# A change to a kernel

A Trainium2 kernel in Tile. Each change is traced through the code before it is run; then its result is given, and at the end why.

## The inputs

From the reference program:

~~~python
D_MODEL = 1024
BATCH = 1
SEQ = 2048
DEPTH = 1
DEC_BATCH = 1
DEC_SEQ = 32
PAST_LEN = 256
CHUNK = 64
BAND_CHUNKS = 8
A_WINDOW = BAND_CHUNKS * CHUNK
N_HEADS_A = 8
HEAD_DIM_A = 64
WIDTH_A = N_HEADS_A * HEAD_DIM_A
REL_CLIP = 256
N_HEADS_B = 4
KEY_DIM_B = 64
VAL_DIM_B = 128
WIDTH_BK = N_HEADS_B * KEY_DIM_B
WIDTH_BV = N_HEADS_B * VAL_DIM_B
GATE_RANK = 16
GATE_TAU = 16.0
GLA_BLOCK = 16
N_MEM = 256
N_HEADS_MEM = 4
HEAD_DIM_MEM = D_MODEL // N_HEADS_MEM
D_FF = -(-(8 * D_MODEL) // (3 * 256)) * 256
MIX_WIDTH = WIDTH_A + WIDTH_BV
IN_SIZES = (WIDTH_A, WIDTH_A, WIDTH_A, WIDTH_BK, WIDTH_BK, WIDTH_BV, GATE_RANK, WIDTH_BV)
IN_OFFSETS = tuple(int(v) for v in np.cumsum(IN_SIZES)[:-1])
IN_WIDTH = sum(IN_SIZES)
EPS = 1e-6
kernel_name = "hybrid_chunkband_gla_stream_step"
_drawn_inputs = setup_inputs
def setup_inputs(seed: int = 0) -> dict:
    key = jax.random.key(seed)
    ks = iter(jax.random.split(key, 40))
    nrm = lambda shape, scale: jax.random.normal(next(ks), shape, jnp.float32) * scale
    gain = lambda shape: 1.0 + nrm(shape, 0.05)
    a_keep = min(A_WINDOW, PAST_LEN)
    L = DEPTH
    return {
        "x_prompt": nrm((BATCH, SEQ, D_MODEL), 1.0),
        "x_sample": nrm((DEC_BATCH, DEC_SEQ, D_MODEL), 1.0),
        "mem_prompt": nrm((BATCH, N_MEM, D_MODEL), 1.0),
        "cache_a_k": nrm((L, DEC_BATCH, a_keep, N_HEADS_A, HEAD_DIM_A), 1.0),
        "cache_a_v": nrm((L, DEC_BATCH, a_keep, N_HEADS_A, HEAD_DIM_A), 1.0),
        "state_gla": nrm((L, DEC_BATCH, N_HEADS_B, KEY_DIM_B, VAL_DIM_B), 1.0),
        "cache_mem_k": nrm((L, DEC_BATCH, N_MEM, N_HEADS_MEM, HEAD_DIM_MEM), 1.0),
        "cache_mem_v": nrm((L, DEC_BATCH, N_MEM, N_HEADS_MEM, HEAD_DIM_MEM), 1.0),
        "g_pre_mix": gain((L, D_MODEL)),
        "w_in": nrm((L, D_MODEL, IN_WIDTH), D_MODEL ** -0.5),
        "rel_bias": nrm((L, N_HEADS_A, 2 * REL_CLIP + 1), 0.2),
        "w_alpha2": nrm((L, GATE_RANK, WIDTH_BK), GATE_RANK ** -0.5),
        "b_alpha": nrm((L, WIDTH_BK), 0.1),
        "g_gla_out": gain((L, WIDTH_BV)),
        "w_o": nrm((L, MIX_WIDTH, D_MODEL), MIX_WIDTH ** -0.5),
        "g_post_mix": gain((L, D_MODEL)),
        "g_pre_mem": gain((L, D_MODEL)),
        "g_mem": gain((L, D_MODEL)),
        "w_mq": nrm((L, D_MODEL, D_MODEL), D_MODEL ** -0.5),
        "w_mk": nrm((L, D_MODEL, D_MODEL), D_MODEL ** -0.5),
        "w_mv": nrm((L, D_MODEL, D_MODEL), D_MODEL ** -0.5),
        "w_mo": nrm((L, D_MODEL, D_MODEL), D_MODEL ** -0.5),
        "g_post_mem": gain((L, D_MODEL)),
        "g_pre_ffn": gain((L, D_MODEL)),
        "w_ffn_gate": nrm((L, D_MODEL, D_FF), D_MODEL ** -0.5),
        "w_ffn_up": nrm((L, D_MODEL, D_FF), D_MODEL ** -0.5),
        "w_ffn_down": nrm((L, D_FF, D_MODEL), D_FF ** -0.5),
        "g_post_ffn": gain((L, D_MODEL)),
    }
def setup_inputs(seed=0):
    import zlib
    import numpy as np
    out = dict(_drawn_inputs(seed))
    spreads = {}
    factors = {}
    for name, (base, spread) in spreads.items():
        noise = np.random.default_rng([zlib.crc32(name.encode()), seed]).standard_normal(out[name].shape)
        drawn = base * np.exp(spread * noise) if base else spread * noise
        out[name] = __import__('jax').numpy.asarray(drawn.astype(out[name].dtype))
    for name, factor in factors.items():
        out[name] = (out[name] * factor).astype(out[name].dtype)
    return out
~~~

## The kernel

This version passes the check below. Parts that the changes do not touch are left out, as marked.

~~~python
from contextlib import ExitStack
from functools import partial
import concourse.bass as bass
import concourse.tile as tile
from concourse import mybir
from concourse._compat import with_exitstack
F32 = mybir.dt.float32
F32R = mybir.dt.float32r
AF = mybir.ActivationFunctionType
ALU = mybir.AluOpType
AX = mybir.AxisListType
PSUM = bass.MemoryType.PSUM
DRAM = bass.MemoryType.DRAM
P = 128
D = 1024
KT = D // P
TP = 2048
TS = 32
# ... lines 19 to 21 left out
NMEM = 256
# ... lines 23 to 38 left out
def encoder_step(ctx, tc, ins, outs):
    nc = tc.nc
    PE, ACT, DVE, POOL, SP = nc.tensor, nc.scalar, nc.vector, nc.gpsimd, nc.sync
    ACT.preload_act_table_set("natural_log_exp_and_others")
    cpool = ctx.enter_context(tc.tile_pool(name="cpool", bufs=1))
    wph = ctx.enter_context(ExitStack())
    wp = wph.enter_context(tc.tile_pool(name="wpool", bufs=4))
    dpool = ctx.enter_context(tc.tile_pool(name="dpool", bufs=1, space=DRAM))
    RW = dict(reuse_waits="tile")
    PRI = 4000
    QLEAD = 0.5
    ident = cpool.tile([P, P], F32, name="ident")
    with tc.high_priority(offset=2 * PRI):
        SP.dma_start(ident, ins["c_ident"])
# ... lines 53 to 57 left out
    def load_gain(gname):
        gt = cpool.tile([P, KT], F32, name=gname)
# ... lines 60 to 63 left out
    def split(hi, lo, src, lo_eng=None):
        ACT.copy(hi, src)
        if lo_eng is None:
# ... lines 67 to 69 left out
    def rstd_of(pool, ps_ap, n, count, name, bufs=2):
# ... lines 71 to 74 left out
    def norm_fm(pool, pspool, xs, n, name, tag="dense", rbufs=2):
        acc = pool.tile([P, n], F32, tag="nacc", name=name + "_acc")
        for k in range(KT):
# ... lines 78 to 83 left out
        ps = pspool.tile([P, 512], F32, tag=tag, name=name + "_ps")
        PE.matmul(ps[:, :n], lhsT=ones, rhs=acc, start=True, stop=True)
        return rstd_of(pool, ps[:, :n], n, D, name + "_r", rbufs)
    def apply_split(pool, xs, g, r, n, dst, name):
        for k in range(KT):
            hf = pool.tile([P, n], F32, tag="hf", name=f"{name}_hf{k}")
            DVE.scalar_tensor_tensor(out=hf, in0=xs[k], scalar=g[:, k : k + 1], in1=r, op0=ALU.mult, op1=ALU.mult)
            hi, lo = dst[k]
            split(hi, lo, hf, POOL)
# ... lines 93 to 107 stand in the diff
            hi, lo = w_piece(wp, v, f"{name}_{k0}", lo_eng)
            res += [(hi[:, k], lo[:, k]) for k in range(kk)]
        return res
    def mm3(ps, parts, first=True, last=True, skip=False):
        seq = []
        for (lh, ll), (rh, rl) in parts:
            seq += [(lh, rh), (lh, rl), (ll, rh)]
        for i, (a, b) in enumerate(seq):
            PE.matmul(ps, lhsT=a, rhs=b, start=first and i == 0, stop=last and i == len(seq) - 1, skip_group_check=skip)
    def weave(*lists, lead=1.0):
        todo = [((i + 0.5) / len(items) * (1.0 if li else lead), li, i, it) for li, items in enumerate(lists) for i, it in enumerate(items)]
        return [it for *_, it in sorted(todo, key=lambda x: x[:3])]
    BLK = [(0, 512), (512, 512), (1024, 512), (1536, 544)]
# ... lines 121 to 128 left out
    glow = [dpool.tile([16, n], F32, name=f"glow{b}") for b, (_, n) in enumerate(BLK)]
    vrd = [[dpool.tile([n, 256], F32, name=f"vrd{b}_{c}") for c in range(4)] for b, (_, n) in enumerate(BLK)]
# ... lines 131 to 142 left out
    def pieces(blocks, t0, t1):
        res = []
        for b, (s, n) in enumerate(blocks):
            lo, hi = max(t0, s), min(t1, s + n)
            if lo < hi:
                res.append((b, lo - s, hi - s, lo - t0))
        return res
    win = ins["w_in"][0]
    with ExitStack() as ph:
        lp = ph.enter_context(tc.tile_pool(name="al", bufs=2))
        kp = ph.enter_context(tc.tile_pool(name="ac", bufs=1))
        up = ph.enter_context(tc.tile_pool(name="au", bufs=3))
        gp = ph.enter_context(tc.tile_pool(name="ag", bufs=1))
        mp = ph.enter_context(tc.tile_pool(name="am", bufs=10))
        sp = ph.enter_context(tc.tile_pool(name="as", bufs=2))
        xp = ph.enter_context(tc.tile_pool(name="ax", bufs=5))
        pb = ph.enter_context(tc.tile_pool(name="apb", bufs=2, space=PSUM))
        pq = ph.enter_context(tc.tile_pool(name="apq", bufs=1, space=PSUM))
        po_ = ph.enter_context(tc.tile_pool(name="apo", bufs=1, space=PSUM))
        pd = ph.enter_context(tc.tile_pool(name="apd", bufs=2, space=PSUM))
        pm = ph.enter_context(tc.tile_pool(name="apm", bufs=2, space=PSUM))
        def xtile(name):
            return xp.tile([P, 1088], F32, tag="xw", name=name)
        def norm_tile(src, tn, g, x_dst, h_dst, name, t_in=None, t_out=None, dst=None):
            xt = xtile(name + "_xt")[:, :D] if t_in is None else t_in
            with tc.high_priority(offset=0 if t_in is None else 2 * PRI):
                SP.dma_start(xt[:tn], src)
            xT = (xtile(name + "_xT") if t_out is None else t_out)[:, : KT * tn].rearrange("p (k n) -> p k n", k=KT)
            for hh in range(2):
                pst = pm.tile([P, 4, P], F32, tag="gla", name=f"{name}_ps{hh}") if dst is None else pb.tile([P, 4, P], F32, tag="band", name=f"{name}_ps{hh}")
                for j in range(4):
                    PE.transpose(pst[:, j, :tn], xt[:tn, (hh * 4 + j) * P : (hh * 4 + j + 1) * P], ident[:tn, :tn])
                (ACT.copy if hh else DVE.tensor_copy)(xT[:, hh * 4 : hh * 4 + 4], pst[:, :, :tn])
            if x_dst is not None:
                SP.dma_start(x_dst.rearrange("(k p) n -> p k n", p=P), xT)
            sq = xt[:, : KT * tn].rearrange("p (k n) -> p k n", k=KT)
            ACT.activation(sq, xT, AF.Square)
            ps = pm.tile([P, 512], F32, tag="gla", name=name + "_n")
            if dst is None:
# ... lines 182 to 184 left out
                PE.matmul(ps[:, :tn], lhsT=ones, rhs=sq[:, 0], start=True, stop=True)
            else:
                for k in range(KT):
                    PE.matmul(ps[:, :tn], lhsT=ones, rhs=sq[:, k], start=k == 0, stop=k == KT - 1)
            r = rstd_of(sp, ps[:, :tn], tn, D, name + "_r", 1)
            if dst is None:
                for k in range(KT):
                    DVE.scalar_tensor_tensor(out=xT[:, k], in0=xT[:, k], scalar=g[:, k : k + 1], in1=r, op0=ALU.mult, op1=ALU.mult)
                SP.dma_start(h_dst.rearrange("(k p) n -> p k n", p=P), xT)
            else:
                for k in range(KT):
                    DVE.scalar_tensor_tensor(out=sq[:, k], in0=xT[:, k], scalar=g[:, k : k + 1], in1=r, op0=ALU.mult, op1=ALU.mult)
                    split(dst[k][:, 0], dst[k][:, 1], sq[:, k], POOL)
        def first_block():
            load_gain("g_pre_mix")
            mv = [mp.tile([P, 2, 544], F32R, tag="mov", name=f"mv0_{k}") for k in range(KT)]
            for t in range(BLK[0][1] // P):
                if t < 2:
                    t_in = gp.tile([P, 9 * P], F32, tag="W", name=f"x0_{t}", bufs=2)[:, :D]
                    t_out = lp.tile([P, 2 * 640], F32, tag="nb", name=f"h0_{t}")
                else:
                    t_in, t_out = xtile(f"x0_{t}")[:, :D], xtile(f"h0_{t}")
                tt = slice(t * P, (t + 1) * P)
                norm_tile(ins["x_prompt"][0, tt, :], P, gains["g_pre_mix"], x0d[0][:, tt], None, f"h0_{t}", t_in, t_out, [m[:, :, tt] for m in mv])
            return mv
        def make_h(b):
            s, n = BLK[b]
            items = []
            t = 0
            while t < n:
                g0 = s + t
                tn = P if g0 < TP else TS
                src = ins["x_prompt"][0, g0 : g0 + tn, :] if g0 < TP else ins["x_sample"][0]
                items.append(partial(norm_tile, src, tn, gains["g_pre_mix"], x0d[b][:, t : t + tn], hd[b][:, t : t + tn], f"h{b}_{t}"))
                t += tn
            return items
        def load_mov(src, n, name, order=range(KT)):
            mv = {}
            for k in order:
                raw = sp.tile([P, 544], F32, tag="hr", name=f"{name}_r{k}")[:, :n]
                SP.dma_start(raw, src[k * P : (k + 1) * P, :])
                m_ = mp.tile([P, 2, 544], F32R, tag="mov", name=f"{name}_{k}")
                split(m_[:, 0, :n], m_[:, 1, :n], raw)
                mv[k] = m_
            return mv
        def split_k(ks, kraw):
            for e in range(2):
                own, oth = slice(e * 64, e * 64 + 64), slice(64 - e * 64, 128 - e * 64)
                ACT.copy(ks[own, e], kraw[own])
                DVE.tensor_tensor(out=ks[oth, e], in0=kraw[own], in1=ks[own, e].bitcast(F32), op=ALU.subtract)
        def proj(b, mv):
# ... lines 236 to 238 left out
            def fm(col, mw, dst, sc, name):
                w = load_w(wp, win, col, mw, name)
                st = sp.tile([P, 544], F32, tag="st", name=name + "_st")
                c0 = 0
                for ci, cn in enumerate(chunks):
                    ps = pd.tile([P, 512], F32, tag="dense", name=f"{name}_ps{ci}")
                    mm3(ps[:mw, :cn], [(w[k], (mv[k][:, 0, c0 : c0 + cn], mv[k][:, 1, c0 : c0 + cn])) for k in range(KT)])
                    if sc is None:
                        DVE.tensor_copy(st[:mw, c0 : c0 + cn], ps[:mw, :cn])
                    else:
                        ACT.mul(st[:mw, c0 : c0 + cn], ps[:mw, :cn], sc)
                    c0 += cn
                if dst is not None:
                    SP.dma_start(dst, st[:mw, :n])
                return st
            def k_out(st, cc):
                for j in range(5):
# ... lines 256 to 280 stand in the diff
                kst = sp.tile([P, 2, 544], F32R, tag="kst", name=f"ks{b}_{c}", bufs=1)
                split_k(kst[:, :, :n], st[:, :n])
                SP.dma_start(kad[b][c], kst[:, :, :n].bitcast(F32))
                if last:
                    k_out(st, c * P)
            items = []
            for half in range(2):
                for c in (2 * half, 2 * half + 1):
# ... lines 289 to 300 stand in the diff
        at_p = [kp.tile([P, P], F32, name=f"at{h}") for h in range(HB)]
        for h in range(HB):
            POOL.memset(at_p[h][64:128, 0:64], 0.0)
        wal = kp.tile([32, 256], F32, name="wal")
        ggla = kp.tile([P, 512], F32, name="ggla")
        anti = up.tile([P, P], F32, tag="prt", bufs=2, name="anti")
        def bias_rows():
# ... lines 308 to 314 left out
        def bias_head(h):
# ... lines 316 to 320 left out
            for j in range(2):
                ps = pb.tile([P, 512], F32, tag="band", name=f"flp{h}_{j}")
                PE.matmul(ps[:, :320], lhsT=anti, rhs=fl[:, j * 320 : j * 320 + 320], start=True, stop=True)
# ... lines 324 to 351 left out
        def split_q(qraw, n, name):
            qd = lp.tile([P, 2, 256], F32R, tag="qd", name=name)
            ql = lp.tile([P, 256], F32R, tag="ql", name=name + "_l")
            for e in range(2):
                own, oth = slice(e * 64, e * 64 + 64), slice(64 - e * 64, 128 - e * 64)
                ACT.copy(qd[own, e, :n], qraw[own, :n])
                ACT.copy(qd[oth, e, :n], qraw[own, :n])
                DVE.tensor_tensor(out=ql[own, :n], in0=qraw[own, :n], in1=qd[own, e, :n].bitcast(F32), op=ALU.subtract)
            return qd, ql
        def scores(ps_out, qd, ql, ks, e, q0, nq, k0, ncol):
            own = slice(e * 64, e * 64 + 64)
            PE.matmul(ps_out, lhsT=qd[:, e, q0 : q0 + nq], rhs=ks[:, e, k0 : k0 + ncol], start=True, stop=False)
            PE.matmul(ps_out, lhsT=ql[own, q0 : q0 + nq], rhs=ks[own, e, k0 : k0 + ncol], start=False, stop=True)
# ... lines 365 to 371 stand in the diff
            v = lp.tile([P, 6, P], F32, tag="v", name=f"v{t0}_{c}")
            for b, lo, hi, off in pieces(BLK, tk0 * P, (t0 + 2) * P):
                SP.dma_start(ks[:, :, off : off + hi - lo].bitcast(F32), kad[b][c][:, :, lo:hi])
                SP.dma_start(v[:, off // P : (off + hi - lo) // P, :], vad[b][c // 2][lo:hi, (c % 2) * P : (c % 2) * P + P].rearrange("(j p) d -> p j d", p=P))
            if t0 % 4 == 0:
                nb = lp.tile([P, 2, 640], F32, tag="nb", name=f"nb{t0}_{c}")
                SP.dma_start(nb, nbd[2 * c : 2 * c + 2].rearrange("h p j -> p h j"))
# ... lines 379 to 385 stand in the diff
                nkt = t - f0 + 1
                ncol = nkt * P
                k0 = (f0 - tk0) * P
                b0 = 640 - ncol
                po = po_.tile([P, 512], F32, tag="po", name=f"po{t}_{c}")
                for e in range(2):
# ... lines 392 to 395 left out
                    for j in range(nh):
                        ps = pb.tile([P, 512], F32, tag="band", name=f"s{t}_{h}_{j}")
                        scores(ps[:, :w], qd, ql, ks, e, tt * P, P, k0 + j * w, w)
                        halves.append(ps[:, :w])
# ... lines 400 to 402 left out
                    while j0 < nkt:
                        cnt = min(3, nkt - j0)
                        ptp = pq.tile([P, 4, P], F32, tag="pt", name=f"pt{t}_{h}_{j0}")
                        for j in range(cnt):
                            PE.transpose(ptp[:, j, :], pr[:, (j0 + j) * P : (j0 + j + 1) * P], ident)
                        ACT.copy(prt[:, j0 : j0 + cnt, :], ptp[:, :cnt, :])
                        j0 += cnt
                    for j in range(nkt):
                        PE.matmul(po[e * 64 : e * 64 + 64, :P], lhsT=v[:, k0 // P + j, e * 64 : e * 64 + 64], rhs=prt[:, j, :], start=j == 0, stop=j == nkt - 1)
                DVE.tensor_copy(osb[:, tt * P : (tt + 1) * P], po[:, :P])
            (b, lo, hi, _), = pieces(BLK, t0 * P, t0 * P + 256)
            SP.dma_start(od[b][c * P : (c + 1) * P, lo:hi], osb)
        def band_sample(c):
# ... lines 416 to 422 stand in the diff
            SP.dma_start(kc, ins["cache_a_k"][0, 0].rearrange("(j p) h d -> p j (h d)", p=P)[:, :, c * P : (c + 1) * P])
            pst = pq.tile([P, 4, P], F32, tag="pt", name=f"kcp_{c}")
            for j in range(2):
                PE.transpose(pst[:, j, :], kc[:, j, :], ident)
            split_k(ks[:, :, :NMEM].rearrange("p e (a b) -> p e a b", a=2), pst[:, 0:2, :])
            SP.dma_start(ks[:, :, NMEM:NK].bitcast(F32), kad[bl][c][:, :, n0 : n0 + TS])
            v = lp.tile([P, 6, P], F32, tag="v", name=f"sv_{c}")
            SP.dma_start(v[:, 0:2, :], ins["cache_a_v"][0, 0].rearrange("(j p) h d -> p j (h d)", p=P)[:, :, c * P : (c + 1) * P])
            SP.dma_start(v[:TS, 2, :], vad[bl][c // 2][n0 : n0 + TS, (c % 2) * P : (c % 2) * P + P])
# ... lines 432 to 438 stand in the diff
                ps = pb.tile([P, 512], F32, tag="band", name=f"ss_{h}")
                scores(ps[:TS, :NK], qd, ql, ks, e, 0, TS, 0, NK)
                pr = soft_unit([ps[:TS, :NK]], nb[:TS, e, :NK], TS, NK, f"su_{h}")
                ptp = pq.tile([P, 4, P], F32, tag="pt", name=f"spt_{h}")
                prt = up.tile([P, 5, P], F32, tag="prt", bufs=2, name=f"sprt_{h}")
                for j in range(2):
                    PE.transpose(ptp[:, j, :TS], pr[:TS, j * P : (j + 1) * P], ident[:TS, :TS])
                PE.transpose(ptp[:TS, 2, :TS], pr[:TS, 256:288], ident[:TS, :TS])
                ACT.copy(prt[:, 0:2, :TS], ptp[:, 0:2, :TS])
                ACT.copy(prt[:TS, 2, :TS], ptp[:TS, 2, :TS])
                for j in range(3):
                    kk = P if j < 2 else TS
                    PE.matmul(po[e * 64 : e * 64 + 64, :TS], lhsT=v[:kk, j, e * 64 : e * 64 + 64], rhs=prt[:kk, j, :TS], start=j == 0, stop=j == 2)
            DVE.tensor_copy(osb[:, :TS], po[:, :TS])
            SP.dma_start(od[bl][c * P : (c + 1) * P, n0 : n0 + TS], osb[:, :TS])
# ... lines 454 to 459 left out
        def gla_gates(tk, n, name):
            (b, lo, hi, _), = pieces(BLK, tk, tk + n)
            ga = gp.tile([32, P], F32, tag="ga", name=name + "_ga", bufs=2)
            POOL.memset(ga, 1.0)
            SP.dma_start(ga[:16, :n], glow[b][:, lo:hi])
            kq = gp.tile([P, 2, 2, P], F32, tag="kq", name=name + "_kq", bufs=2)
# ... lines 466 to 468 left out
            v = gp.tile([P, 512], F32, tag="gv", name=name + "_v", bufs=2)
            rg = gp.tile([P, 512], F32, tag="rg", name=name + "_r")
            for c in range(2):
                SP.dma_start(v[:n, c * 256 : (c + 1) * 256], vrd[b][c][lo:hi])
                SP.dma_start(rg[:n, c * 256 : (c + 1) * 256], vrd[b][2 + c][lo:hi])
            zps = pm.tile([P, 512], F32, tag="gla", name=name + "_z")
            PE.matmul(zps[:n, :256], lhsT=ga[:17, :n], rhs=wal[:17, :], start=True, stop=True)
# ... lines 476 to 490 left out
        def gla_mix(tk, n, st, name, kq, v, laR, sg):
# ... lines 492 to 495 left out
            for f in range(2):
                W = gp.tile([P, 9, P], F32, tag="W", name=f"{name}_W{f}", bufs=2)
                for i0, cnt in ((0, 4), (4, 4), (8, 1)) if n == P else ((0, 8),):
                    eps_ = pm.tile([P, 512], F32, tag="gla", name=f"{name}_e{f}{i0}")
                    ev = eps_[:, : cnt * n].rearrange("p (a b) -> p a b", a=cnt)
                    for i in range(2):
                        PE.matmul(ev, lhsT=laR[:n, i, f * P : (f + 1) * P], rhs=tall[:n, i0 : i0 + cnt, :n], start=i == 0, stop=i == 1)
# ... lines 503 to 512 left out
                Ws.append(W)
                cqs.append(cq)
            for f in range(2):
                W = Ws[f]
                for e in range(2):
# ... lines 518 to 521 left out
                    sps = pm.tile([P, 8, 64], F32, tag="gla", name=f"{name}_s{h}")
                    at = at_p[h]
                    if n == P:
                        PE.matmul(sps[0:64, 7, :], lhsT=W[rs, 1, 0:64], rhs=W[rs, 1, 64:128], start=True, stop=True)
# ... lines 526 to 575 left out
        def attn(b):
            t0 = BLK[b][0] // P
# ... lines 578 to 586 left out
            bands = [partial(band_group, t0 + 2 * (i % 2), i // 2) for i in range(8)]
            if b == NB - 1:
                for c in range(4):
                    bands.insert(2 + 3 * c if c < 3 else 9, partial(band_sample, c))
            items = [partial(gates, order[0])]
            for i, o in enumerate(order):
                items += bands[i * len(bands) // len(order) : (i + 1) * len(bands) // len(order)]
                if i + 1 < len(order):
                    items.append(partial(gates, order[i + 1]))
                items.append(partial(mix, o))
            if b == NB - 1:
                items.append(states_out)
            return items
# ... lines 600 to 602 left out
        def out_proj(b):
            s, n = BLK[b]
            chunks = even_split(n, 512)
            mv, y, ys, accs = {}, [], [], []
            order = (4, 5, 6, 7, 0, 1, 2, 3)
            def first():
                mv.update(load_mov(od[b], n, f"om{b}", order))
                y.extend(xtile(f"y1_{b}_{j}")[:, : 2 * n].rearrange("p (k n) -> p k n", k=2) for j in range(4))
                ys.extend(y[k // 2][:, k % 2] for k in range(KT))
                accs.append(xtile(f"acc1_{b}")[:, : 2 * n].rearrange("p (k n) -> p k n", k=2))
            def square(k, name):
                if k == 0:
                    ACT.activation(accs[0][:, 0], ys[0], AF.Square)
                else:
                    sq = sp.tile([P, 544], F32, tag="st", name=f"{name}_{b}_{k}")[:, :n]
                    ACT.activation(sq, ys[k], AF.Square)
                    DVE.tensor_tensor(out=accs[0][:, 0], in0=accs[0][:, 0], in1=sq, op=ALU.add)
            def rstd(name):
                acc, c0 = accs[0], 0
                for ci, cn in enumerate(chunks):
                    ps = pm.tile([P, 512], F32, tag="gla", name=f"{name}_{b}_ps{ci}")
                    PE.matmul(ps[:, :cn], lhsT=ones, rhs=acc[:, 0, c0 : c0 + cn], start=True, stop=True)
# ... lines 625 to 627 left out
            def tile_m(m):
                w = load_w(wp, ins["w_o"][0], m * P, P, f"wo{b}_{m}")
                c0 = 0
                for ci, cn in enumerate(chunks):
                    ps = pd.tile([P, 512], F32, tag="dense", name=f"wops{b}_{m}_{ci}")
                    mm3(ps[:, :cn], [(w[k], (mv[k][:, 0, c0 : c0 + cn], mv[k][:, 1, c0 : c0 + cn])) for k in order])
                    (ACT.copy if m % 2 else DVE.tensor_copy)(ys[m][:, c0 : c0 + cn], ps[:, :cn])
                    c0 += cn
                square(m, "sqa")
            def resid(j):
                acc = accs[0]
                for k in (2 * j, 2 * j + 1):
                    xr = sp.tile([P, 544], F32, tag="hr", name=f"x0r{b}_{k}")[:, :n]
# ... lines 641 to 650 left out
            fin = [partial(rstd, "sqa")] + [partial(resid, j) for j in range(4)] + [partial(rstd, "sqb")] + [partial(scale, j) for j in range(4)]
            return [first], [partial(tile_m, m) for m in range(KT)], fin
        def mem_kv():
            mv = []
            def first(tag):
                mv.clear()
                for k2 in range(KT // 2):
                    m_ = mp.tile([P, 2, 544], F32R, tag="mov", name=f"mm{tag}_{k2}")
                    for j in range(2):
                        raw = sp.tile([P, 544], F32, tag="hr", name=f"mm{tag}_r{k2}_{j}")[:, :NMEM]
                        SP.dma_start(raw, hmd[(2 * k2 + j) * P : (2 * k2 + j + 1) * P, :])
                        v = m_[:, :, j * NMEM : (j + 1) * NMEM]
                        split(v[:, 0], v[:, 1], raw)
                        mv.append(v)
            def key(m):
                w = load_w(wp, ins["w_mk"][0], m * P, P, f"wmk{m}")
                ps = pd.tile([P, 512], F32, tag="dense", name=f"mkps{m}")
                mm3(ps[:, :NMEM], [(w[k], (mv[k][:, 0, :NMEM], mv[k][:, 1, :NMEM])) for k in range(KT)])
                kf = sp.tile([P, 544], F32, tag="st", name=f"mkf{m}")
                DVE.tensor_copy(kf[:, :NMEM], ps[:, :NMEM])
                SP.dma_start(mkd[m * P : (m + 1) * P, :], kf[:, :NMEM])
# ... lines 672 to 678 stand in the diff
                w = load_w(wp, ins["w_mv"][0], g4 * 256, 256, f"wmv{g4}")
# ... lines 680 to 686 stand in the diff
            return [partial(first, 0)] + [partial(key, m) for m in range(KT)], [partial(first, 1)] + [partial(value, g) for g in range(4)]
        def mem_q0():
            n = CB[0][1]
            mv = {}
            def first():
                mv.update(load_mov(h1d[0][:, :n], n, "hq0"))
            def query(m):
                w = load_w(wp, ins["w_mq"][0], m * P, P, f"wmq0_{m}")
                ps = pd.tile([P, 512], F32, tag="dense", name=f"mqps0_{m}")
                mm3(ps[:, :n], [(w[k], (mv[k][:, 0, :n], mv[k][:, 1, :n])) for k in range(KT)])
                qf = sp.tile([P, 544], F32, tag="st", name=f"qf0_{m}")[:, :n]
                ACT.mul(qf, ps[:, :n], 0.0625)
# ... lines 699 to 705 stand in the diff
        consts = [bias_rows] + [partial(bias_head, h) for h in range(HA)] + [gla_consts]
        consts += [partial(load_gain, g) for g in ("g_post_mix", "g_pre_mem", "g_mem", "g_post_mem", "g_pre_ffn", "g_post_ffn")]
        merge(proj(0, mvs[0]), consts + make_h(1))
        prefetch(1)
        for b in range(NB):
            if b + 2 < NB:
                merge(make_h(b + 2))
            if b == NB - 2:
                for tt in range(2):
                    norm_tile(ins["mem_prompt"][0, tt * P : (tt + 1) * P, :], P, gains["g_mem"], None, hmd[:, tt * P : (tt + 1) * P], f"hm{tt}")
            pre = [partial(prefetch, b + 2)] if b + 2 < NB else []
            if b < NB - 2:
                dense = proj(b + 1, mvs[b + 1]) + pre
            elif b == NB - 2:
                kv1, kv2 = mem_kv()
                o1, o2, fin = out_proj(0)
                dense = proj(b + 1, mvs[b + 1])
                dense = dense[:-2] + o1 + dense[-2:] + o2 + kv1[:1] + weave(fin, kv1[1:])
            else:
# ... lines 725 to 727 left out
                dense = p1 + p2 + kv2[:1] + weave(pfin, kv2[1:]) + o1 + o2 + q0[:1] + weave(fin, q0[1:])
            merge(attn(b), dense, lead=LEAD[b])
# ... lines 730 to 732 left out
    with ExitStack() as ph:
        hp = ph.enter_context(tc.tile_pool(name="bh", bufs=3, **RW))
        kv = ph.enter_context(tc.tile_pool(name="bkv", bufs=1, **RW))
        sp = ph.enter_context(tc.tile_pool(name="bs", bufs=2, **RW))
# ... lines 737 to 739 left out
        mp = ph.enter_context(tc.tile_pool(name="bmo", bufs=9, **RW))
        np_ = ph.enter_context(tc.tile_pool(name="bn", bufs=2, **RW))
        xps = [ph.enter_context(tc.tile_pool(name="bx0", bufs=8, **RW)), xp1]
        pd = ph.enter_context(tc.tile_pool(name="bpd", bufs=3, space=PSUM, **RW))
        pt = ph.enter_context(tc.tile_pool(name="bpt", bufs=1, space=PSUM, **RW))
# ... lines 745 to 747 left out
        kTp = kv.tile([P, 2, KT, NMEM], F32R, name="kTp")
        vTp = kv.tile([P, 2, 2, D], F32R, name="vTp")
        def load_kv():
            for q in range(4):
                raw = sp.tile([P, 2, NMEM], F32, tag="kvr", name=f"kr{q}", bufs=3)
                SP.dma_start(raw, mkd[q * 256 : (q + 1) * 256, :].rearrange("(m p) n -> p m n", p=P))
                split(kTp[:, 0, 2 * q : 2 * q + 2], kTp[:, 1, 2 * q : 2 * q + 2], raw)
            for q in range(4):
                raw = sp.tile([P, 2, NMEM], F32, tag="kvr", name=f"vr{q}", bufs=3)
                SP.dma_start(raw, mvd[:, q * 256 : (q + 1) * 256].rearrange("(t p) n -> p t n", p=P))
                split(vTp[:, 0, :, q * 256 : (q + 1) * 256], vTp[:, 1, :, q * 256 : (q + 1) * 256], raw)
        def mem_h(b):
            s, n = CB[b]
            mv = []
            for k in range(KT):
                raw = hp.tile([P, 416], F32, tag="hr", name=f"h1_{b}_{k}")
                for bb, lo, hi, off in pieces(BLK, s, s + n):
                    SP.dma_start(raw[:, off : off + hi - lo], h1d[bb][k * P : (k + 1) * P, lo:hi])
                m_ = (mpa if k < 5 else mpb).tile([P, 2, 416], F32R, tag="mov", name=f"m2_{b}_{k}")
                split(m_[:, 0], m_[:, 1], raw)
                mv.append(m_)
            return mv
        def mem_q(b, mv, m):
            w = load_w(wp, ins["w_mq"][0], m * P, P, f"wmq{b}_{m}")
            ps = pd.tile([P, 512], F32, tag="dense", name=f"mqps{b}_{m}")
            mm3(ps[:, : CB[b][1]], [(w[k], (mv[k][:, 0], mv[k][:, 1])) for k in range(KT)])
            qo = sp.tile([P, 416], F32, tag="qo", name=f"qo{b}_{m}", bufs=1)
            ACT.mul(qo, ps[:, : CB[b][1]], 0.0625)
            SP.dma_start(qmd[b][m * P : (m + 1) * P, :], qo)
        def mem_attn(b):
# ... lines 778 to 784 left out
            def queries(h):
                q2 = []
                qfs = []
                for m in (2 * h, 2 * h + 1):
                    qf = sp.tile([P, 416], F32, tag="qf", name=f"qf{b}_{m}", bufs=3)
                    SP.dma_start(qf, qmd[b][m * P : (m + 1) * P, :])
                    q_ = sp.tile([P, 2, 416], F32R, tag="qsp", name=f"q2{b}_{m}", bufs=4)
# ... lines 792 to 795 left out
            def head(h, q2, qfs):
                if npr < n:
# ... lines 798 to 801 left out
                    pst = pt.tile([P, 2, NMEM], F32, tag="tr", name=f"kst{h}")
# ... lines 803 to 808 left out
                for qi, (q0, nq, who) in enumerate(qt):
# ... lines 810 to 815 left out
                    st = sp.tile([P, 4], F32, tag="st4", name=f"mst{b}_{h}_{qi}", bufs=4)
# ... lines 817 to 834 left out
                    m_ = ((mpa if len(mo) < 5 else mpb) if b == len(CB) - 1 else mp).tile([P, 2, 416], F32R, tag="mov", name=f"mo{b}_{h}_{j}")
# ... lines 836 to 844 left out
                ps = pd.tile([P, 512], F32, tag="dense", name=f"mops{b}_{m}")
# ... lines 846 to 867 left out
        mv = mem_h(1)
        out = []
        for b in range(len(CB)):
# ... lines 871 to 874 left out
            if b + 2 < len(CB):
                mv = mem_h(b + 2)
# ... lines 877 to 884 left out
    with ExitStack() as ph:
        def pool(name, bufs):
            return ph.enter_context(tc.tile_pool(name=name, bufs=bufs, **RW))
        mps = {i: pool(f"cm{i}", 1) for i in (5, 6)}
        gp = pool("cg", 4)
        wp = pool("cw", 4)
        uu = pool("cu", UB)
        sp = pool("cs", 4)
# ... lines 893 to 896 left out
        pd = ph.enter_context(tc.tile_pool(name="cpd", bufs=6, space=PSUM, **RW))
        pt = ph.enter_context(tc.tile_pool(name="cpt", bufs=1, space=PSUM, **RW))
# ... lines 899 to 905 left out
        def ffn_raw(b):
            s, n = CF[b]
            raw = {}
# ... lines 909 to 919 left out
                m_ = mps[len(ops)].tile([P, 2, HK, 348], F32R, tag="mov", name=f"mf{b}_{len(ops)}")
# ... lines 921 to 934 left out
        def unit_w(src, g, name):
            with tc.high_priority(offset=PRI):
                raw = []
                for kh in range(2):
                    r = wp.tile([P, HK, 2, P], F32, tag="wraw", name=f"{name}_r{kh}", bufs=WRB)
# ... lines 940 to 944 left out
                    w = wp.tile([P, 2, HK, P], F32R, tag="wsp", name=f"{name}_s{len(ops)}", bufs=WSB)
# ... lines 946 to 964 left out
            X, Y, Z = (pd.tile([P, 512], F32, tag="dense", name=f"{name}_{c}")[:, :n] for c in "XYZ")
# ... lines 966 to 982 left out
        for b, (s, n) in enumerate(CF):
# ... lines 984 to 1001 left out
                    raw_d = wp.tile([P, KT, P], F32, tag="wraw", name=f"wd{b}_{f}_r", bufs=WRB)
                    SP.dma_start(raw_d, ins["w_ffn_down"][0][f * P : (f + 1) * P, :].rearrange("p (k m) -> p k m", k=KT))
                    for q in range(2):
                        w = wp.tile([P, 2, HK, P], F32R, tag="wsp", name=f"wd{b}_{f}_{q}", bufs=WSB)
# ... lines 1006 to 1021 left out
                        ps = pd.tile([P, 512], F32, tag="dense", name=f"pdn{b}_{gs[0]}_{m}_{ci}")
# ... lines 1023 to 1032 left out
            def rows(c0):
                res, t = [], 0
                while t < n:
                    g0 = s + c0 + t
                    tn = min(P, n - t, TP - g0 if g0 < TP else P)
# ... lines 1038 to 1044 left out
                return mps[i].tile([P, KT, 348], F32, tag="mov", name=name)
            def finish(ci, xrs, yos, pools):
                a = acc[ci]
                psn = pn.tile([P, 512], F32, tag="dense", name=f"n5_{b}_{ci}_ps")
# ... lines 1049 to 1057 left out
                for i, (t, tn, dst) in enumerate(rows(ci * n)):
                    yo = yos(i)
                    for hh in range(2):
                        pool, tag = pools[hh % len(pools)]
                        pst = pool.tile([P, 4, P], F32, tag=tag, name=f"yt{b}_{ci}_{t}_{hh}")
# ... lines 1063 to 1066 left out
            def residual_rows(ci):
# ... lines 1068 to 1071 left out
                for i, (t, tn, _) in enumerate(rows(ci * n)):
                    xt = spare(1 + i, f"xtl{i}")[:, :, :P]
                    for hh in range(2):
                        pst = pt.tile([P, 4, P], F32, tag="tr", name=f"xtp{i}_{hh}")
# ... lines 1076 to 1080 left out
            def finish_rows(ci, xts):
                rw = rows(ci * n)
                psn = pd.tile([P, 512], F32, tag="dense", name="nl_ps")
# ... lines 1084 to 1089 left out
                pst = {}
                for hh in range(2):
                    for i, (t, tn, _) in enumerate(rw):
                        pst[i, hh] = pd.tile([P, 4, P], F32, tag="dense", name=f"ytl{i}_{hh}")
# ... lines 1094 to 1102 left out
            for g in range(NF // 2):
                u = gate_up(g, last and g == NF // 2 - 1)
                if not last:
                    if g == NF // 2 - 3:
                        raw = ffn_raw(b + 1)
# ... lines 1108 to 1153 left out
def kernel(**inputs):
# ... lines 1155 to 1164 left out
    for name, a in host.items():
        arrays[f"in_{name}_dram"] = a
        ins[name] = nc.dram_tensor(f"in_{name}_dram", a.shape, _mybir.dt.from_np(a.dtype), kind="ExternalInput").ap()
# ... lines 1168 to 1173 left out
~~~

## The check

Each version is built for the chip and then run in the instruction-level simulator with its race detector on. The run must end, and the outputs must be finite and agree with the reference within bounds. A version can fail by a data race, a semaphore race, a deadlock, NaN or inf, wrong values, a read of memory that it has not written, or a refusal by the build. The simulator fills memory that was never written with NaN and refuses most reads of bytes that still belong to an earlier tile. Tile gives a tile its slot at its first write; tiles of one tag take their slots in the order in which the code first writes them, while other ready work may be reordered; a deadlock over slots is found when the kernel is built.

## Change 1, to the kernel above

~~~diff
--- before.py
+++ after.py
@@ -93,15 +93,15 @@
     def w_piece(wp, src, name, lo_eng=None):
         kk, m = src.shape[1], src.shape[2]
         with tc.high_priority(offset=PRI):
-            raw = wp.tile([P, 512], F32, tag="wraw", name=name + "_r")[:, : kk * m].rearrange("p (k m) -> p k m", k=kk)
+            raw = wp.tile([P, 544], F32, tag="wraw", name=name + "_r")[:, : kk * m].rearrange("p (k m) -> p k m", k=kk)
             SP.dma_start(raw, src)
-            w = wp.tile([P, 2, 512], F32R, tag="wsp", name=name + "_s")
+            w = wp.tile([P, 2, 544], F32R, tag="wsp", name=name + "_s")
             hi = w[:, 0, : kk * m].rearrange("p (k m) -> p k m", k=kk)
             lo = w[:, 1, : kk * m].rearrange("p (k m) -> p k m", k=kk)
             split(hi, lo, raw, lo_eng)
         return hi, lo
     def load_w(wp, src, c0, width, name, lo_eng=None):
-        kk = 512 // max(width, 128)
+        kk = 544 // max(width, 128)
         res = []
         for k0 in range(0, KT, kk):
             v = src[k0 * P : (k0 + kk) * P, c0 : c0 + width].rearrange("(k p) m -> p k m", p=P)
@@ -256,25 +256,34 @@
                     w_ = P if j < 4 else TS
                     pst = pd.tile([P, 512], F32, tag="dense", name=f"kst{cc}_{j}")
                     PE.transpose(pst[:w_, :P], st[:, j * P : j * P + w_], ident)
-                    ko = sp.tile([P, 256], F32, tag="stt", name=f"ko{cc}_{j}")[:, :P]
+                    ko = sp.tile([P, 272], F32, tag="stt", name=f"ko{cc}_{j}")[:, :P]
                     DVE.tensor_copy(ko[:w_], pst[:w_, :P])
                     if j < 4:
                         SP.dma_start(outs["a_k_p"][0, 0].rearrange("t h d -> t (h d)")[j * P : (j + 1) * P, cc : cc + P], ko)
                     else:
                         SP.dma_start(outs["a_k_s"][0, 0].rearrange("t h d -> t (h d)")[:, cc : cc + P], ko[:TS])
-            def tm(col, dst, name, out_c=None):
-                w = load_w(wp, win, col, 256, name)
+            def tm(col, dst, name, out_c=None, low=None):
+                width = 256 if low is None else 272
+                w = load_w(wp, win, col, width, name)
+                if low is not None:
+                    lt = sp.tile([P, 544], F32, tag="st", name=name + "_low")
                 for ti, (t, tn) in enumerate(tiles):
                     ps = pd.tile([P, 512], F32, tag="dense", name=f"{name}_ps{ti}")
-                    mm3(ps[:tn, :256], [((mv[k][:, 0, t : t + tn], mv[k][:, 1, t : t + tn]), w[k]) for k in range(KT)])
-                    st = sp.tile([P, 256], F32, tag="stt", name=f"{name}_st{ti}")
-                    (ACT.copy if ti % 2 else DVE.tensor_copy)(st[:tn], ps[:tn, :256])
-                    SP.dma_start(dst[t : t + tn], st[:tn])
+                    mm3(ps[:tn, :width], [((mv[k][:, 0, t : t + tn], mv[k][:, 1, t : t + tn]), w[k]) for k in range(KT)])
+                    st = sp.tile([P, 272], F32, tag="stt", name=f"{name}_st{ti}")[:, :width]
+                    (ACT.copy if ti % 2 else DVE.tensor_copy)(st[:tn], ps[:tn, :width])
+                    SP.dma_start(dst[t : t + tn], st[:tn, :256])
+                    if low is not None:
+                        pst = pd.tile([P, 512], F32, tag="dense", name=f"{name}_lps{ti}")
+                        PE.transpose(pst[:16, :tn], st[:tn, 256:272], ident[:tn, :tn])
+                        ACT.copy(lt[:16, t : t + tn], pst[:16, :tn])
                     if out_c is not None:
                         if tn == P:
                             SP.dma_start(outs["a_v_p"][0, 0].rearrange("t h d -> t (h d)")[t : t + P, out_c : out_c + 256], st)
                         else:
                             SP.dma_start(outs["a_v_s"][0, 0].rearrange("t h d -> t (h d)")[:, out_c : out_c + 256], st[:TS])
+                if low is not None:
+                    SP.dma_start(low, lt[:16, :n])
             last = b == NB - 1
             def keys(c):
                 st = fm(512 + c * P, P, None, None, f"wka{b}_{c}")
@@ -289,12 +298,11 @@
                     items.append(partial(fm, c * P, P, qad[b][c], -0.125, f"wqa{b}_{c}"))
                     items.append(partial(keys, c))
                 items.append(partial(tm, 1024 + half * 256, vad[b][half], f"wva{b}_{half}", half * 256 if last else None))
-            items.append(partial(fm, 2560, 16, glow[b], None, f"wg{b}"))
             for c in range(2):
                 items.append(partial(fm, 1536 + c * P, P, qbd[b][c], 0.125, f"wqb{b}_{c}"))
                 items.append(partial(fm, 1792 + c * P, P, kbd[b][c], None, f"wkb{b}_{c}"))
             for c in range(4):
-                items.append(partial(tm, (2048, 2304, 2576, 2832)[c], vrd[b][c], f"wvr{b}_{c}"))
+                items.append(partial(tm, (2048, 2304, 2576, 2832)[c], vrd[b][c], f"wvr{b}_{c}", low=glow[b] if c == 1 else None))
             return items
         tall = kp.tile([P, 9, P], F32R, name="tall")
         gmask = kp.tile([P, 7, 64], F32, name="gmask")
@@ -365,7 +373,7 @@
         nbs = {}
         def band_group(t0, c):
             tk0 = max(0, t0 - 4)
-            qraw = lp.tile([P, 256], F32, tag="qraw", name=f"q{t0}_{c}")
+            qraw = lp.tile([P, 256], F32, tag="qraw", name=f"q{t0}_{c}", bufs=1)
             for b, lo, hi, off in pieces(BLK, t0 * P, t0 * P + 256):
                 SP.dma_start(qraw[:, off : off + hi - lo], qad[b][c][:, lo:hi])
             ks = lp.tile([P, 2, 768], F32R, tag="ks", name=f"ks{t0}_{c}")
@@ -379,7 +387,7 @@
                 nbs[c] = nb
             nb = nbs[c]
             qd, ql = split_q(qraw, 256, f"qs{t0}_{c}")
-            osb = lp.tile([P, 256], F32, tag="osb", name=f"o{t0}_{c}")
+            osb = lp.tile([P, 256], F32, tag="osb", name=f"o{t0}_{c}", bufs=1)
             for tt in range(2):
                 t = t0 + tt
                 f0 = max(0, t - 4)
@@ -416,7 +424,7 @@
             NK = NMEM + TS
             bl = NB - 1
             n0 = TP - BLK[bl][0]
-            qraw = lp.tile([P, 256], F32, tag="qraw", name=f"sq_{c}")
+            qraw = lp.tile([P, 256], F32, tag="qraw", name=f"sq_{c}", bufs=1)
             SP.dma_start(qraw[:, :TS], qad[bl][c][:, n0 : n0 + TS])
             ks = lp.tile([P, 2, 768], F32R, tag="ks", name=f"sks_{c}")
             kc = up.tile([P, 640], F32, tag="sb", name=f"kc_{c}")[:, :256].rearrange("p (a b) -> p a b", a=2)
@@ -432,7 +440,7 @@
             nb = lp.tile([P, 2, 640], F32, tag="nb", name=f"snb_{c}")
             SP.dma_start(nb[:TS, :, :NK], nbd[2 * c : 2 * c + 2, :TS, 256 : 256 + NK].rearrange("h p j -> p h j"))
             qd, ql = split_q(qraw, TS, f"sqs_{c}")
-            osb = lp.tile([P, 256], F32, tag="osb", name=f"so_{c}")
+            osb = lp.tile([P, 256], F32, tag="osb", name=f"so_{c}", bufs=1)
             po = po_.tile([P, 512], F32, tag="po", name=f"spo_{c}")
             for e in range(2):
                 h = 2 * c + e
@@ -672,7 +680,7 @@
                 for j in range(2):
                     pst = pd.tile([P, 512], F32, tag="dense", name=f"mkt{m}_{j}")
                     PE.transpose(pst[:, :P], kf[:, j * P : (j + 1) * P], ident)
-                    ko = sp.tile([P, 256], F32, tag="stt", name=f"mko{m}_{j}")[:, :P]
+                    ko = sp.tile([P, 272], F32, tag="stt", name=f"mko{m}_{j}")[:, :P]
                     ACT.copy(ko, pst[:, :P])
                     SP.dma_start(outs["mem_k"][0, 0].rearrange("t h d -> t (h d)")[j * P : (j + 1) * P, m * P : (m + 1) * P], ko)
             def value(g4):
@@ -680,7 +688,7 @@
                 for tt in range(2):
                     ps = pd.tile([P, 512], F32, tag="dense", name=f"mvps{g4}_{tt}")
                     mm3(ps[:, :256], [((mv[k][:, 0, tt * P : (tt + 1) * P], mv[k][:, 1, tt * P : (tt + 1) * P]), w[k]) for k in range(KT)])
-                    vf = sp.tile([P, 256], F32, tag="stt", name=f"mvf{g4}_{tt}")
+                    vf = sp.tile([P, 272], F32, tag="stt", name=f"mvf{g4}_{tt}")[:, :256]
                     DVE.tensor_copy(vf, ps[:, :256])
                     SP.dma_start(mvd[tt * P : (tt + 1) * P, g4 * 256 : (g4 + 1) * 256], vf)
                     SP.dma_start(outs["mem_v"][0, 0].rearrange("t h d -> t (h d)")[tt * P : (tt + 1) * P, g4 * 256 : (g4 + 1) * 256], vf)
@@ -699,7 +707,7 @@
                 SP.dma_start(qmd[0][m * P : (m + 1) * P, :], qf)
             return [first] + [partial(query, m) for m in range(KT)]
         mvs = {}
-        LEAD = (0.5, 0.5, 0.5, 0.5)
+        LEAD = (0.5, 0.5, 0.5, 0.4)
         def prefetch(b):
             mvs[b] = load_mov(hd[b], BLK[b][1], f"mv{b}")
         mvs[0] = first_block()
~~~

### Trace

1. The diff by hunk.
- `w_piece`: `wraw` goes from [P,512] to [P,544] and `wsp` from [P,2,512] to [P,2,544]. `load_w` takes `kk` from 544.
- `k_out`: tag `stt` goes from 256 to 272 columns, sliced to `:P`.
- `tm`: new `low` argument, width 272, a new `lt` tile on tag `st`, and a new `dense` PSUM tile per token tile for a transpose. It ends with a DMA into `low`.
- `proj` items: the 16-row `fm` for `glow[b]` is removed, and `tm` with c == 1 gets `low=glow[b]`.
- `band_group` and `band_sample`: `qraw` and `osb` go to `bufs=1`.
- Memory `key` and `value`: `stt` is 272 wide, sliced to 128 or 256.
- `LEAD[3]` goes from 0.5 to 0.4.

2. Does the new `kk` change other loads? Width 128 gives 544 // 128 = 4, and width 256 gives 544 // 256 = 2, both as before. Width 272 gives 2, so `k0` is 0, 2, 4, 6 and `kk * m` is 544, exactly the tile width. At k0 = 6 the rows are 768 to 1024, the end of D. With m = 128 or 256 the slice is 512 of 544, and the last 32 columns are neither written nor read. Four pieces per `tm` still meet `bufs=4`, so all eight k views can be live together.

3. Are the 272 columns the right ones? The offsets from `IN_SIZES` are 0, 512, 1024, 1536, 1792, 2048, 2560, 2576. For c == 1 the columns are 2304 to 2576: values 2304 to 2560, then the gate's 2560 to 2576. The removed call took column 2560, width 16, scale `None`. Local columns 256:272 are the same set, and the next `tm` begins at 2576 as before.

4. Does the product keep its meaning? In `mm3` the left part is the token split and the right is `w[k]`, so the terms are hi·hi, hi·lo, lo·hi. The old `fm` summed the same three products with the sides exchanged. The output is [tn,272] fp32, 1088 bytes, inside one 2 KiB bank. The start flag is on the first of 24 matmuls and stop on the last. The Trainium skill's PSUM page bounds a matmul output by one bank, which holds here.

5. Transpose, first trip: `PE.transpose(pst[:16, :tn], st[:tn, 256:272], ident[:tn, :tn])` with tn = 128 reads [128,16] and writes [16,128]. Input, identity and output are F32. `st` is `[:, :width]` with width 272, so columns 256:272 exist and were written by the copy from `ps[:tn, :width]`. In the last block's final trip t = 512 and tn = 32: input [32,16], identity [32,32], output [16,32]. `ACT.copy` then reads exactly those rows and columns from partition 0.

6. Is `lt` complete before `SP.dma_start(low, lt[:16, :n])`? The `tiles` definition is in left-out lines, but the same list must cover all rows of `vrd[b][c]`, which are n rows read by `gla_gates`. For n = 512 the copies fill 0:128, 128:256, 256:384, 384:512; for n = 544 also 512:544. `glow[b]` is [16,n], so the shapes agree. Tile orders the five ACT writes before the DMA through the tile.

7. Do the slots cycle? Tag `dense` has `bufs=2` and the order ps0, pst0, ps1, pst1. ps0 is freed by the copy into st0; pst0 needs only st0 and the other slot; ps1 takes ps0's slot; pst1 waits for ps1's copy and the slots already freed. No write waits on a later one. `stt` has two slots, each freed by its DMA and transpose. `lt` holds one of two `st` slots inside one item, in which no other `st` tile is made. An earlier `fm` tile is freed by its DMA, its `split_k` or its `k_out` transposes, all issued before.

8. Is the output path still shaped right? `vrd[b][1]` receives `st[:tn, :256]`. `out_c` is given only by the `wva` items, where `low` is None and width is 256, so the output DMAs from `st` match 256 columns.

9. Is `glow[b]` now written too late? For b = 0, `merge(proj(0), ...)` precedes `attn(0)`. For later blocks `proj(b + 1)` is merged beside `attn(b)` and `attn(b + 1)` follows. With b = NB - 2, `dense[:-2]` keeps the c == 1 item, and `dense[-2:]` are c = 2 and 3. All of them precede `attn(3)`. The DRAM tile's write is thus traced before `ga[:16, :n]` reads it, the same tile under the same name.

10. Single `qraw`: the DMA fills it and `split_q` reads it; the next group's DMA waits for those reads. `split_q` writes `qd` and `ql`, which keep their two slots and depend only on earlier groups' scores. In `band_sample` only `[:, :TS]` is filled and only n = TS is read. For single `osb`, tt = 0 and 1 fill 256 columns and one DMA empties it. The next group's first copy waits for that DMA, which depends on nothing in the next group. This costs overlap and closes no cycle.

11. Lead: `weave` scales only the first list's positions, so the attention items of block 3 move earlier against `dense`, each list keeping its own order. Their inputs come from projections merged before. Any dense item that reads attention output sees it issued no later than with 0.5. The reverse direction would need block 3 attention to read results of this dense list; the DMA loads in the printed attention lines read only `qad`, `kad`, `vad`, `glow`, `vrd`, `nbd` and caches. The definition of `merge` is left out.

12. Space in phase one, per partition: `wraw` 4 × 128 = 512, `wsp` 4 × 256 = 1024, `stt` 2 × 64 = 128, growth 1664 bytes. Single `qraw` and `osb` each return 1024, 2048 in all. The net is 384 bytes less. The second phase still uses `wp`, so it grows by 1536 bytes with no return; several of its tiles are in left-out lines, so its total cannot be formed. PSUM allocation is unchanged: the new tile shares `dense`.

13. `value` and `key` slice `stt` to 256 and 128, matching their DMAs, so nothing there changes shape. The riskiest new access is the transpose of `st[:tn, 256:272]` into `lt`; it is closed by the copy `st[:tn], ps[:tn, :width]` and by the column sum in step 3. The remaining doubt is the 1536 bytes in phase two. The forecast is that the version passes.

Verdict before the run: it passes the check (chance of passing: 85 in 100).

### Result

The version passed the check.

## Why change 1 passed

A near version deadlocked:

~~~text
DeadlockException: Deadlock detected!
Tile g2_ga_2960 (needed by I-2961, InstMemset from kernel.py::471) is waiting for a slot of tag 'ga' of pool 'ag' (bufs=2); all of that tag's slots are held by g0_ga_2202, g1_ga_2496.
Tile g2_kq_2963 (needed by I-2964, InstDMACopy from kernel.py::475) is waiting for a slot of tag 'kq' of pool 'ag' (bufs=2); all of that tag's slots are held by g0_kq_2205, g1_kq_2499.
Tile wvr0_1_4_s_1516 (needed by I-1517, InstTensorCopy from kernel.py::65) is waiting for a slot of tag 'wsp' of pool 'wpool' (bufs=4); all of that tag's slots are held by wvr0_1_0_s_1496, wvr0_1_1_s_1501, wvr0_1_2_s_1506, wvr0_1_3_s_1511.
[cut]
~~~

From that version to this one (the hunks that bear on the fault; 4 others are left out):

~~~diff
--- before.py
+++ after.py
@@ -94,7 +94,7 @@
         kk, m = src.shape[1], src.shape[2]
         with tc.high_priority(offset=PRI):
-            raw = wp.tile([P, 512], F32, tag="wraw", name=name + "_r")[:, : kk * m].rearrange("p (k m) -> p k m", k=kk)
+            raw = wp.tile([P, 544], F32, tag="wraw", name=name + "_r")[:, : kk * m].rearrange("p (k m) -> p k m", k=kk)
             SP.dma_start(raw, src)
-            w = wp.tile([P, 2, 512], F32R, tag="wsp", name=name + "_s")
+            w = wp.tile([P, 2, 544], F32R, tag="wsp", name=name + "_s")
             hi = w[:, 0, : kk * m].rearrange("p (k m) -> p k m", k=kk)
             lo = w[:, 1, : kk * m].rearrange("p (k m) -> p k m", k=kk)
@@ -102,5 +102,5 @@
         return hi, lo
     def load_w(wp, src, c0, width, name, lo_eng=None):
-        kk = 512 // max(width, 128)
+        kk = 544 // max(width, 128)
         res = []
         for k0 in range(0, KT, kk):
~~~

The easiest place to break is the wider load in `tm`. Its item keeps every `wsp` piece live, because each token tile's `mm3` runs over all `KT` = 8 views of `w`. With `width` = 272, `kk = 544 // max(width, 128)` gives 2, so there are four pieces and `wpool` has `bufs=4`. The tile `[P, 2, 544]` holds exactly 2 × 272 columns per half.

The near version kept `kk = 512 // max(width, 128)`, which is 1 for 272, so eight pieces were needed. Its message shows this: `wvr0_1_4_s_1516` waits for tag `wsp` while `wvr0_1_0_s_1496` to `wvr0_1_3_s_1511` hold all four slots. The suffixes 0 to 4 are `k0` stepping by 1. The first token tile's sum cannot finish without pieces 4 to 7, and the later token tiles still need pieces 0 to 3. The `ga` and `kq` waits are likely downstream: `gla_gates` for a later tile stalls behind the block's unfinished projection.

The deciding rule, that a tile needs a free slot of its tag at its first write, comes from the statement of the check and the message. The single `qraw` and `osb` buffers return 2048 bytes per partition in phase one against 1664 of growth; whether it would fit without them is not run.

On a chip. No chip run of this version is shown, and a pass in the simulator leaves that open.

The trace in hindsight. The forecast was right. Step 2 decided it: `kk` = 2 for width 272, "Four pieces per `tm` still meet `bufs=4`", the very count that the near version broke. Recounted: 24 matmuls, 1088 bytes in a bank, 1664 bytes of growth, 2048 returned, 384 net less, 1536 in phase two. The pass settles the open doubt in step 12 over phase two's space, and those in step 6 (the left-out `tiles`) and step 11 (the left-out `merge`) for this build. Step 9 relied on `merge` too, but the reads are of the same DRAM tiles.

To carry over. When a weight load is widened, recompute how many pieces it is cut into and compare the pieces live together with the `bufs` of their tag; here 512 // 272 = 1 needed eight slots of four, and 544 // 272 = 2 needed four.
